# Two-layer encoder trunk with four mixer branches and mixture of experts

A Trainium2 kernel in Tile, and a series of changes to it. Each change is traced through the code, then its result is given.

Each layer runs four mixers (`gmlp`, `attention`, `mlstm`, `poolmix`) as generators, writes their outputs to `YT` in DRAM, and merges them under gates in `merge_main` before an output projection and a mixture of 16 experts. Most products with weights use a high and a low F32R part of each operand; `Weights` loads the weights through the sync queue and splits them on ScalarE and VectorE or GpSimd. Large tiles share 45 SBUF slots of tag "S", matmul outputs share eight PSUM banks of tag "P", and small tiles come from pools with their own counts. Dependencies between engines are derived from the tiles that each instruction reads and writes. The last expert is added in PSUM through a one-hot matrix `ohT`, and `finish_last` normalises the sum and stores the result.

## The kernel

This version passes the check below. Parts that the changes do not touch are left out, as marked.

~~~python
import math
from contextlib import ExitStack
import numpy as np
import concourse.bass as bass
import concourse.tile as tile
from concourse import mybir
from concourse._compat import with_exitstack
F32 = mybir.dt.float32
F32R = mybir.dt.float32r
BF = mybir.dt.bfloat16
I32 = mybir.dt.int32
AF = mybir.ActivationFunctionType
OP = mybir.AluOpType
AX = mybir.AxisListType
DEPTH = 2
S = 1024
D = 1024
MW = 256
NE = 16
CAP = 128
N_IN = 6672
ALPHA = float((2 * DEPTH) ** 0.25)
EPS = 1e-5
NEG = -1e30
RTW = 896
# ... lines 26 to 36 left out
C_ID, C_MF, C_MB, C_J, C_P, C_INV, C_EDGE = 0, 128, 256, 384, 392, 393, 395
NCONST = C_EDGE + 32
WHOLE_K = 3
def _constants():
# ... lines 41 to 68 left out
    return c, c2, t5
full = slice(None)
class Weights:
    def __init__(self, nc, slot):
        self.nc, self.slot = nc, slot
        self.p, self.raw, self.hl = [], {}, {}
        self.nload = self.nsplit = self.ndone = 0
        self.raw_max, self.prep_max, self.budget = 2, 2, 99
        self.stop = self.hold = 1 << 30
        self.pool, self.whole = set(), set()
    def add(self, shape, loads, ready=None, parts=False):
        self.p.append((shape, loads, ready, parts))
        return len(self.p) - 1
    def load(self):
        shape, loads, _, parts = self.p[self.nload]
        if parts:
            t = [self.slot(shape, F32R, "wp") for _ in loads]
            for p, (sl, ap) in zip(t, loads):
                self.nc.sync.dma_start(p[sl].bitcast(F32), ap)
            self.raw[self.nload] = tuple(t)
            self.nload += 1
            return
        t = self.slot(shape, F32, "wraw")
        for sl, ap in loads:
            self.nc.sync.dma_start(t[sl], ap)
        self.raw[self.nload] = t
        self.nload += 1
    def can_load(self):
        if self.nload >= min(len(self.p), self.stop):
            return False
        r = self.p[self.nload][2]
        return r is None or r()
    def loads(self):
        while (self.can_load() and self.nload - self.nsplit < self.raw_max
               and self.nload + self.nsplit - 2 * self.ndone < self.budget):
            self.load()
    def split(self):
        i = self.nsplit
        shape = self.p[i][0]
        raw = self.raw.pop(i)
        if i in self.whole or self.p[i][3]:
            self.hl[i] = raw
            self.nsplit += 1
            return
        hi = self.slot(shape, F32R, "whi")
        lo = self.slot(shape, F32R, "wlo")
        self.nc.scalar.copy(hi, raw)
        (self.nc.gpsimd if i in self.pool else self.nc.vector).tensor_tensor(lo, raw, hi.bitcast(F32), op=OP.subtract)
        self.hl[i] = (hi, lo)
        self.nsplit += 1
    def step(self):
        if self.nsplit < min(self.nload, self.hold) and self.nsplit - self.ndone < self.prep_max:
            self.split()
        self.loads()
    def get(self, i):
        while self.nsplit <= i:
            if self.nload == self.nsplit:
                assert self.can_load()
                self.load()
            self.split()
        return self.hl[i]
    def done(self, i):
        self.hl.pop(i)
        self.ndone += 1
@with_exitstack
def tile_encoder_trunk(ctx: ExitStack, tc: tile.TileContext, I, out, dbg=None, depth=DEPTH):
    nc = tc.nc
    sp = ctx.enter_context(tc.tile_pool(name="slots", bufs=45))
    io = ctx.enter_context(tc.tile_pool(name="io", bufs=1))
    hp_ = ctx.enter_context(tc.tile_pool(name="half", bufs=3))
    cp = ctx.enter_context(tc.tile_pool(name="const", bufs=1))
    sm = ctx.enter_context(tc.tile_pool(name="small", bufs=2))
    ps = ctx.enter_context(tc.tile_pool(name="psum", bufs=8, space=bass.MemoryType.PSUM))
    dp = ctx.enter_context(tc.tile_pool(name="dram", bufs=1, space=bass.MemoryType.DRAM))
    ctx.enter_context(tc.manual_schedule())
    def slot(shape, dtype=F32, name="s"):
        return sp.tile(shape, dtype, tag="S", name=name)
    def half(shape, dtype=F32, name="h"):
        return hp_.tile(shape, dtype, tag="H", name=name)
    def bank(name="pt"):
        return ps.tile([128, 512], F32, tag="P", name=name)
    def dram(shape, name):
        return dp.tile(shape, F32, name=name)
    W = Weights(nc, slot)
    cst = cp.tile([128, NCONST], F32, name="cst")
# ... lines 154 to 156 left out
    ones = cp.tile([128, 128], F32, name="ones")
    nc.gpsimd.memset(ones, 1.0)
    mhalf = cp.tile([128, 32], F32, name="mhalf")
    nc.gpsimd.memset(mhalf, -0.5)
    tri_b = cp.tile([128, 128], BF, name="tri_b")
    iota_b = cp.tile([128, 128], BF, name="iota_b")
    ones_b = cp.tile([128, 128], BF, name="ones_b")
    nc.gpsimd.memset(ones_b, 1.0)
    aux = cp.tile([128, 8, NE, 5], BF, name="aux")
    pw_bd = cp.tile([128, 2, 128], F32, name="pw_bd")
# ... lines 167 to 174 left out
    def toeplitz():
        t5 = slot([33, RTW], F32, "t5")
        nc.gpsimd.dma_start(t5, I["t5"])
        rb = cp.tile([33, 4], F32, name="rb")
        nc.gpsimd.memset(rb[32:33, :], 1.0)
        nc.gpsimd.dma_start(rb[0:32, :], I["rel_bias"])
        for h in range(4):
            tb = slot([128, RTW], F32, "tb")
            for c0, n in ((0, 383), (384, 511)):
                p = bank()
                nc.tensor.matmul(p[:, :n], rb[:, h:h + 1].to_broadcast([33, 128]), t5[:, c0:c0 + n],
                                 start=True, stop=True)
                nc.scalar.copy(tb[:, c0:c0 + n], p[:, :n])
            for c0, n in ((0, 383), (384, 511)):
                nc.gpsimd.dma_start(RT[h][:, c0:c0 + n], tb[:, c0:c0 + n])
    def toep(dst, h, off, n):
        nc.gpsimd.dma_start(dst, bass.AP(tensor=RT.tensor, offset=RT.offset + h * 128 * RTW + off + 127,
                                         ap=[[RTW - 1, 128], [1, n]]))
    RT = dram([4, 128, RTW], "RT")
    GD = [dram([4, 8, 128, S], f"GD{l}") for l in range(depth)]
    YT = [[dram([2, 2, 128, S], f"YT{l}_{n}") for n in range(4)] for l in range(depth)]
    VD = [dram([S, MW], f"VD{l}") for l in range(depth)]
    QK = [[dram([128, 2, S], f"QK{l}_{i}") for i in range(2)] for l in range(depth)]
    CO = [dram([128, 8, MW], f"CO{l}") for l in range(depth)]
    RD = [dram([16, 2, 2, 128], f"RD{l}") for l in range(depth)]
    AN = [dram([S, 8], f"AN{l}") for l in range(depth)]
    BN = [dram([S, 8], f"BN{l}") for l in range(depth)]
    X1 = [dram([S, D], f"X1{l}") for l in range(depth)]
    XA = [dram([S, D], f"XA{l}") for l in range(depth)]
    XN = [dram([S, D], f"XN{l}") for l in range(depth)]
    names = {}
    col = {"au": 0, "av": 256, "bq": 512, "bk": 768, "bv": 1024, "cq": 1280, "ck": 1536, "cv": 1792,
           "co": 2048, "ig": 2304, "dx": 2320, "gate": 2576}
    ydone = set()
    P_ORDER = ["av", "au", "bv", "cv", "co", "cq", "ck", "dx", "bq", "bk"]
    FORM_B = {"cq", "ck", "dx", "bq", "bk"}
    BR = [0, 3, 2, 1]
    def add_pieces(l):
        w = I["w_in"][l]
        def cols(c0, n, k0=0, k1=8):
            return w[128 * k0:128 * k1, c0:c0 + n].rearrange("(k p) n -> p k n", p=128)
        for nm in P_ORDER:
            c0 = col[nm]
            if nm in FORM_B:
                names[l, nm] = [W.add([128, 8, 128], [(full, cols(c0 + 128 * ct, 128))]) for ct in range(2)]
            elif nm == "bv":
                names[l, nm] = [(k0, k1, W.add([128, k1 - k0, 272],
                                               [((full, full, slice(0, 256)), cols(c0, 256, k0, k1)),
                                                ((full, full, slice(256, 272)), cols(col["ig"], 16, k0, k1))]))
                                for k0, k1 in ((0, 3), (3, 6), (6, 8))]
            else:
                names[l, nm] = [(k0, k0 + 4, W.add([128, 4, 256], [(full, cols(c0, 256, k0, k0 + 4))]))
                                for k0 in (0, 4)]
        for n in range(4):
            for dt in range(8):
                names[l, "g", n, dt] = W.add([128, 8, 128], [(full, cols(col["gate"] + n * D + dt * 128, 128))])
        for n in BR:
            for k in range(2):
                names[l, "wb", n, k] = W.add([128, S], [(full, I["w_branch"][l, n, 128 * k:128 * k + 128, :])])
                names[l, "ys", n, k] = W.add([128, S], [(full, YT[l][n][k, i]) for i in range(2)],
                                             ready=(lambda l=l, n=n: (l, n) in ydone), parts=True)
        def rows(nm, src):
            for k in range(8):
                names[nm + (k,)] = W.add([128, D], [(full, src[128 * k:128 * k + 128, :])])
        rows((l, "wo"), I["w_out"][l])
        rows((l, "w1", 0), I["w_e1"][l, 0])
        rows((l, "w3", 0), I["w_e3"][l, 0])
        for e in range(1, NE):
            rows((l, "w1", e), I["w_e1"][l, e])
            rows((l, "w2", e - 1), I["w_e2"][l, e - 1])
            rows((l, "w3", e), I["w_e3"][l, e])
        rows((l, "w2", NE - 1), I["w_e2"][l, NE - 1])
        W.whole.update(names[l, "w1", e, WHOLE_K] for e in range(NE))
    sides, posts, lows = [], [], []
    def side_step(q=sides):
# ... lines 250 to 274 left out
    def drain_sides():
        while sides or posts or lows:
            assert any(side_all()) or not sides
    def mm3(p, sh, sl, mh, ml, first, last):
        nc.tensor.matmul(p, sh, mh, start=first, stop=False)
        nc.tensor.matmul(p, sh, ml, start=False, stop=False)
        nc.tensor.matmul(p, sl, mh, start=False, stop=last)
    def bcast_row(dst, src, off, n, eng=None):
        (eng or nc.sync).dma_start(dst, bass.AP(tensor=src.tensor, offset=src.offset + off,
                                                  ap=[[0, 128], [1, n]]))
    def layer_vectors(l, BB=None, early=False):
        b = I["b_in"]
        if BB is None:
            BB = slot([128, 784], F32, "BB")
# ... lines 289 to 291 left out
        BC = slot([128, 512], F32, "BC")
        RV = slot([76, 128], F32, "RV")
        def rows(r0, n, src, off):
            nc.sync.dma_start(RV[r0:r0 + n, :], bass.AP(tensor=src.tensor, offset=src.offset + off,
                                                          ap=[[128, n], [1, 128]]))
# ... lines 297 to 309 left out
        GB = cp.tile([128, 520], F32, name="GB")
# ... lines 311 to 316 left out
        wr = cp.tile([128, 8, NE], F32, name="wr")
        nc.sync.dma_start(wr, I["w_router"][l].rearrange("(k p) e -> p k e", p=128))
        return dict(BB=BB, BC=BC, GB=GB, RV=RV, wsr=wsr, wr=wr)
    def late_vectors(L):
# ... lines 321 to 323 left out
        CV = cp.tile([128, 76], F32, name="CV")
        nc.vector.tensor_copy(CV, p[:, 0:76])
        CVh = cp.tile([128, 32], F32, name="CVh")
# ... lines 327 to 334 left out
    def alloc_xt():
        return [[[slot([128, 2, 512], F32R, f"x{part}{hf}{i}") for i in range(4)] for hf in range(2)]
                for part in "hl"]
    def xt_cols(X, k, c0, n):
        hf, c = divmod(c0, 512)
        return X[hf][k // 2][:, k % 2, c:c + n]
# ... lines 341 to 353 left out
    def ln_stats(z, eps):
        st = sm.tile([128, 2, 6], F32, name="st")
# ... lines 356 to 358 left out
    def ln_mv(st, eps):
        mv = sm.tile([128, 4], F32, name="mv", bufs=4)
        nc.vector.bn_aggr(mv[:, 0:2], st.rearrange("p a b -> p (a b)"))
        nc.vector.tensor_scalar(mv[:, 2:3], mv[:, 1:2], eps, None, op0=OP.add)
        nc.gpsimd.tensor_tensor(mv[:, 3:4], mv[:, 2:3], mhalf[:, 0:1], op=OP.pow)
        return mv
    def ln_apply(zs, mv, g, b, o, spread=1):
        if spread:
            nc.vector.scalar_tensor_tensor(mv[:, 2:3], mv[:, 0:1], -1.0, mv[:, 3:4], op0=OP.mult, op1=OP.mult)
        for hf in range(2):
            ns = slice(512 * hf, 512 * hf + 512)
            if spread and hf >= 2 - spread:
                nc.scalar.activation(o[:, ns], zs[hf], AF.Identity, scale=mv[:, 3:4], bias=mv[:, 2:3])
                nc.gpsimd.tensor_tensor(o[:, ns], o[:, ns], g[:, ns], op=OP.mult)
                nc.gpsimd.tensor_tensor(o[:, ns], o[:, ns], b[:, ns], op=OP.add)
            else:
                nc.vector.scalar_tensor_tensor(o[:, ns], zs[hf], mv[:, 0:1], g[:, ns], op0=OP.subtract, op1=OP.mult)
                nc.vector.scalar_tensor_tensor(o[:, ns], o[:, ns], mv[:, 3:4], b[:, ns], op0=OP.mult, op1=OP.add)
    def halves(x):
        return [x[:, 0:512], x[:, 512:1024]]
    def pair(shape, name, dtype=F32):
        return [slot(shape, dtype, f"{name}{i}") for i in range(2)]
    def transposes_to(yt, src, hf):
        for ct in range(2):
            p = bank("py")
            for k in range(4):
                nc.tensor.transpose(p[:, 128 * k:128 * k + 128], src[:, k, 128 * ct:128 * ct + 128], ident)
            nc.scalar.copy(yt[ct][:, 512 * hf:512 * hf + 512], p)
        yield
    def store_y(l, n, yt):
        for ct in range(2):
            yh, yl = slot([128, S], F32R, "yh"), yt[ct].bitcast(F32R)
            nc.scalar.copy(yh, yt[ct])
            nc.vector.tensor_tensor(yl, yt[ct], yh.bitcast(F32), op=OP.subtract)
            nc.gpsimd.dma_start(YT[l][n][ct, 0], yh.bitcast(F32))
            nc.gpsimd.dma_start(YT[l][n][ct, 1], yt[ct])
            del yh, yl
        ydone.add((l, n))
    def gmlp(l, L, T):
        u, v = T.pop("u"), T.pop("v")
        st = sm.tile([128, 8, 6], F32, name="gst", bufs=1)
        mv = sm.tile([128, 8, 2], F32, name="gmv", bufs=1)
        for t in range(8):
            nc.vector.bn_stats(st[:, t, :], v[t // 4][:, t % 4, :])
            nc.vector.bn_aggr(mv[:, t, :], st[:, t, :])
            if t % 4 == 3:
                yield
        ve = sm.tile([128, 8, 2], F32, name="gve", bufs=1)
        nc.vector.tensor_scalar(ve[:, :, 0], mv[:, :, 1], EPS, None, op0=OP.add)
        nc.gpsimd.tensor_tensor(ve[:, :, 1], ve[:, :, 0], mhalf[:, 0:8], op=OP.pow)
        yield
        for t in range(8):
            vt = v[t // 4][:, t % 4, :]
            nc.vector.tensor_scalar(vt, vt, mv[:, t, 0:1], ve[:, t, 1:2], op0=OP.subtract, op1=OP.mult)
            nc.vector.tensor_tensor(vt, vt, L["GB"][:, 0:256], op=OP.mult)
            if t % 4 == 3:
# ... lines 415 to 432 left out
    def poolmix(l, L, T):
        X2 = T.pop("dx")
        CV = L["CV"]
        yt = pair([128, S], "yd")
        for ct in range(2):
            X = X2[ct]
            A, B = slot([128, 1040], F32, "pa"), slot([128, 1040], F32, "pb")
# ... lines 440 to 449 left out
            C = slot([128, S], F32, "pc")
# ... lines 451 to 466 left out
    def attention(l, L, T):
        qT, kT = T.pop("bq"), T.pop("bk")
        vd = VD[l]
        def rows(r0, ap):
            return bass.AP(tensor=vd.tensor, offset=vd.offset + r0 * MW, ap=ap)
        VA = pair([128, 4, MW], "VA")
# ... lines 473 to 479 left out
        OT = [pair([128, S], f"OT{i}") for i in range(2)]
        MS = sm.tile([128, 16, 4, 2], F32, name="MS", tag="u1", bufs=1)
# ... lines 482 to 484 left out
        def late():
            VB.extend(pair([128, 4, MW], "VB"))
            for kt in range(2):
                nc.gpsimd.dma_start(VB[kt], rows(512 * kt, [[4 * MW, 128], [1, 4 * MW]]))
            biasB.extend(pair([128, 2, 384], "biasB"))
            for h in range(4):
                toep(biasB[h // 2][:, h % 2, :], h, 384, 384)
        def qk(u):
            SL = slot([128, 4, 256], F32, "SL")
            pb = [bank("sq"), bank("sq")]
            k0, k1 = (64 if u == 0 else 0), (192 if u == 7 else 256)
            for h in range(4):
                pr, po = h // 2, 64 * (h % 2)
                if u < 8:
                    ql = qT[pr][po:po + 64, 128 * u:128 * u + 128]
                    kr = kT[pr][po:po + 64, 128 * u - 64 + k0:128 * u - 64 + k1]
                else:
                    hf, r = divmod(u - 8, 4)
                    ql = qT[pr][po:po + 64, 512 * hf + r:512 * hf + 512:4]
                    kr = kT[pr][po:po + 64, r:S:4]
                nc.tensor.matmul(pb[h % 2][:, 256 * pr + k0:256 * pr + k1], ql, kr,
                                 start=True, stop=True)
            for h in range(4):
                if u < 8:
                    bi = biasA[:, h, k0:k1]
                else:
                    hf = (u - 8) // 4
                    bi = biasB[h // 2][:, h % 2, 128 * (1 - hf):128 * (1 - hf) + 256]
                nc.vector.tensor_tensor_reduce(
                    out=SL[:, h, k0:k1], in0=pb[h % 2][:, 256 * (h // 2) + k0:256 * (h // 2) + k1], in1=bi,
                    scale=1.0, scalar=-3.0e38, op0=OP.add, op1=OP.max, accum_out=MS[:, u, h, 0:1])
            st[u] = (SL, k0, k1)
        def ex(u):
            SL, k0, k1 = st[u]
            NM = sm.tile([128, 4], F32, name="NM")
            nc.vector.tensor_scalar(NM, MS[:, u, :, 0], -1.0, None, op0=OP.mult)
            if k0 > 0:
                nc.gpsimd.memset(SL[:, :, 0:k0], 0.0)
            if k1 < 256:
                nc.gpsimd.memset(SL[:, :, k1:256], 0.0)
            for h in range(4):
                nc.scalar.activation(SL[:, h, k0:k1], SL[:, h, k0:k1], AF.Exp, bias=NM[:, h:h + 1],
                                     accum_out=MS[:, u, h, 1:2])
        def tr(u):
            SL, k0, k1 = st[u]
            PT = slot([128, 4, 2, 128], F32, "PT")
            for hp in range(2):
                p = bank("ptr")
                for a in range(2):
                    for kt in range(2):
                        nc.tensor.transpose(p[:, 256 * a + 128 * kt:256 * a + 128 * kt + 128],
                                            SL[:, 2 * hp + a, 128 * kt:128 * kt + 128], ident)
                pv = p.rearrange("p (a k q) -> p a k q", a=2, k=2)
                if hp == 0:
                    nc.scalar.copy(PT[:, 0:2], pv)
                else:
                    nc.vector.tensor_copy(PT[:, 2:4], pv)
            st[u] = PT
        def pvm(u):
            PT = st.pop(u)
            p = bank("pv")
            for h in range(4):
                pr, po = h // 2, 64 * (h % 2)
                for kt in range(2):
                    if u < 8:
                        j = (u + kt) % 8
                        vl = VA[j // 4][:, j % 4, 64 * h:64 * h + 64]
                    else:
                        vl = VB[kt][:, (u - 8) % 4, 64 * h:64 * h + 64]
                    nc.tensor.matmul(p[po:po + 64, 128 * pr:128 * pr + 128], vl, PT[:, h, kt, :],
                                     start=(kt == 0), stop=(kt == 1))
            uu = u % 8
            for pr in range(2):
                nc.scalar.copy(OT[u // 8][pr][:, 128 * uu:128 * uu + 128], p[:, 128 * pr:128 * pr + 128])
        for i in range(16 + 3):
            if 0 <= i - 3 < 16:
                pvm(i - 3)
            if 0 <= i - 2 < 16:
                tr(i - 2)
            if i < 16:
                qk(i)
            if 0 <= i - 1 < 16:
                ex(i - 1)
            yield
            if i == 5:
                late()
            yield
            if i == 10:
                nc.gpsimd.dma_start(AN[l].rearrange("(a q) e -> q a e", q=128),
                                    MS[:, 0:8].rearrange("p a h e -> p a (h e)"))
        del qT, kT, VA, VB, biasA, biasB
        nc.gpsimd.dma_start(BN[l].rearrange("(f i r) e -> i f (r e)", f=2, r=4),
                            MS[:, 8:16].rearrange("p (f r) h e -> p f (r h e)", f=2))
        OS = sm.tile([128, 16, 4, 2], F32, name="OS", tag="u2", bufs=1)
# ... lines 579 to 584 left out
        E = half([128, 4, 16, 4], F32, "attE")
        nc.vector.tensor_tensor(E[:, 0], MS[:, :, :, 0], OS[:, :, :, 0], op=OP.max)
        nc.vector.tensor_tensor(E[:, 1], MS[:, :, :, 0], E[:, 0], op=OP.subtract)
        nc.vector.tensor_tensor(E[:, 2], OS[:, :, :, 0], E[:, 0], op=OP.subtract)
        nc.scalar.activation(E[:, 1:3], E[:, 1:3], AF.Exp)
# ... lines 590 to 596 left out
        for i in range(2):
            for hf in range(2):
                EX = slot([128, 4, 4, 64], F32, "EX")
# ... lines 600 to 619 left out
    def mlstm(l, L, T):
        CV, GB = L["CV"], L["GB"]
        IGF, VV = T.pop("igf"), T.pop("cv")
# ... lines 623 to 630 left out
        R = slot([64, 8, 128], F32, "mrows")
        LI, Z = R2[:, 0, :], R2[:, 1, :]
# ... lines 633 to 650 left out
        gm = sm.tile([64, 2], F32, name="gm", bufs=1)
# ... lines 652 to 658 left out
        cr = sm.tile([1, 5, 64], F32, name="cr", tag="u0", bufs=1)
        def dch(ap, d):
            v = ap.rearrange("o (d c h) -> o d h c", d=2, c=8)[:, d]
            return v if d == 0 else v[:, :, ::-1]
        def dhc(ap, d):
            return ap.rearrange("o (d h c) -> o d h c", d=2, c=8)[:, d]
        for d in range(2):
            for j in range(2):
                nc.vector.tensor_copy(dhc(cr[:, j], d), dch(p[0:1, 64 * j:64 * j + 64], d))
        G0, ME, GZ, MN, MP = [cr[:, i] for i in range(5)]
        def first(ap):
            return ap.rearrange("o (r c) -> o r c", c=8)[:, :, 0]
        nc.vector.tensor_copy(GZ, G0)
# ... lines 672 to 677 left out
        rr = sm.tile([1, 3, 64], F32, name="rr", bufs=1)
# ... lines 679 to 689 left out
        mg = sm.tile([64, 2], F32, name="mg", bufs=1)
        nc.vector.tensor_copy(mg, p[:64, 0:2])
        decP = sm.tile([128, 2, 8, 2], F32, name="decP", bufs=1)
# ... lines 693 to 697 left out
        MT, RR, AA, IW, EM, WS = T0, T1, T2, T3, T4, Z
# ... lines 699 to 711 left out
        CL = sm.tile([128, 4, 2, 8, 4], F32, name="CL", bufs=1)
# ... lines 713 to 744 left out
        CS = pair([128, 8, 2, 65], "CS")
# ... lines 746 to 776 left out
        HS = pair([128, 4, MW], "HS")
        st = {}
        def rload(c):
            Rb = slot([128, 2, 2, 2, 128], F32, "Rb")
            for d in range(2):
                nc.gpsimd.dma_start(Rb[:, d].rearrange("p e a s -> p (e a s)"),
                                    bass.AP(tensor=RD[l].tensor, offset=RD[l].offset + (d * 8 + c) * 512,
                                            ap=[[0, 128], [1, 512]]))
            st["r", c] = Rb
        def ea(c):
            Rb = st["r", c]
            for d in range(2):
                for h in range(4):
                    rv = Rb[:, d, h % 2, h // 2]
                    nc.vector.scalar_tensor_tensor(rv, rv, cA[:, d, c, h:h + 1], maskd[d], op0=OP.add, op1=OP.min)
            nc.scalar.activation(Rb, Rb, AF.Exp)
        def sc(c):
            p = [bank("ps"), bank("ps")]
            cs = slice(128 * c, 128 * c + 128)
            for h in range(4):
                pr, po = h // 2, 64 * (h % 2)
                nc.tensor.matmul(p[h % 2][:, 128 * pr:128 * pr + 128], kT[pr][po:po + 64, cs], qT[pr][po:po + 64, cs],
                                 start=True, stop=True)
            st["s", c] = p
        def wm(c):
            p, Rb = st.pop(("s", c)), st["r", c]
            for e in range(2):
                rv = Rb[:, :, e].rearrange("p d a s -> p d (a s)")
                nc.vector.scalar_tensor_tensor(rv, p[e][:, None, 0:256].to_broadcast([128, 2, 256]), 1.0 / 32, rv,
                                               op0=OP.mult, op1=OP.mult)
        def inter(c):
            pi = [bank("pi"), bank("pi")]
            for h in range(4):
                pr, po = h // 2, 64 * (h % 2)
                nc.tensor.matmul(pi[h % 2][:, 130 * pr:130 * pr + 130],
                                 qT[pr][po:po + 64, 128 * c:128 * c + 128],
                                 CS[pr][po:po + 64, c].rearrange("p d e -> p (d e)"), start=True, stop=True)
            N = half([128, 2, 4, 65], F32, "N")
            for e in range(2):
                nc.scalar.copy(N[:, :, e:4:2, :], pi[e][:, 0:260].rearrange("p (a d e) -> p d a e", a=2, d=2))
            nc.vector.tensor_tensor(N, N, cIW[:, :, c, :][:, :, :, None].to_broadcast([128, 2, 4, 65]), op=OP.mult)
            st["n", c] = N
        def pvm(c):
            Rb, N = st.pop(("r", c)), st["n", c]
            for d in range(2):
                p = bank("po")
                for h in range(4):
                    nc.tensor.matmul(p[:, 65 * h:65 * h + 65], Rb[:, d, h % 2, h // 2], VV[c // 4][:, c % 4, h, :],
                                     start=True, stop=True)
                nc.vector.tensor_tensor(N[:, d], N[:, d], p[:, 0:260].rearrange("p (h e) -> p h e", h=4), op=OP.add)
        def hn(c):
            N = st.pop(("n", c))
            dn = sm.tile([128, 2, 4], F32, name="dn")
            den = N[:, :, :, 64]
            nc.vector.scalar_tensor_tensor(dn, den, -1.0, den, op0=OP.mult, op1=OP.max)
            nc.vector.tensor_tensor(dn, dn, cEM[:, :, c, :], op=OP.max)
            nc.vector.reciprocal(dn, dn)
            nc.vector.tensor_tensor(N[:, :, :, 0:64], N[:, :, :, 0:64],
                                    dn[:, :, :, None].to_broadcast([128, 2, 4, 64]), op=OP.mult)
            nc.vector.tensor_tensor(HS[c // 4][:, c % 4].rearrange("p (h e) -> p h e", h=4), N[:, 0, :, 0:64],
                                    N[:, 1, :, 0:64], op=OP.add)
        rload(0)
        rload(1)
        yield
        for i in range(8 + 3):
            if 0 <= i - 2 < 8:
                pvm(i - 2)
            if 0 <= i - 1 < 8:
                inter(i - 1)
            if i < 8:
                ea(i)
                sc(i)
                if i + 2 < 8:
                    rload(i + 2)
            yield
            if 0 <= i - 1 < 8:
                wm(i - 1)
            yield
            if 0 <= i - 3 < 8:
                hn(i - 3)
            yield
        del qT, kT, qk, CS, VV
        co = pair([128, 4, MW], "co")
        for hf in range(2):
            nc.gpsimd.dma_start(co[hf], CO[l][:, 4 * hf:4 * hf + 4, :])
        yield
        yt = pair([128, S], "yc")
        for hf in range(2):
            H = HS[hf]
            hs = H.rearrange("p c (h e) -> p (c h) e", e=64)
            mu = sm.tile([128, 16], F32, name="mu")
            va = sm.tile([128, 2, 16], F32, name="va")
            SQ = slot([128, 16, 64], F32, "SQ")
            nc.vector.tensor_reduce(mu, hs, axis=AX.X, op=OP.add)
            nc.vector.tensor_scalar(mu, mu, 1.0 / 64, None, op0=OP.mult)
            nc.vector.tensor_tensor(hs, hs, mu[:, :, None].to_broadcast([128, 16, 64]), op=OP.subtract)
            nc.scalar.activation(SQ, hs, AF.Square)
            yield
# ... lines 875 to 885 left out
    def mixers_main(l, L, T, XT, rows):
        BB, BC = L.pop("BB"), L.pop("BC")
# ... lines 888 to 961 left out
        IGF = sm.tile([128, 2, 2, 8, 4], F32, name="IGF", bufs=1)
# ... lines 963 to 973 left out
        VV = pair([128, 4, 4, 65], "VV")
# ... lines 975 to 1032 left out
    def out_split(MG, t):
        ts = slice(128 * (t % 4), 128 * (t % 4) + 128)
        mh, ml = slot([128, 8, 128], F32R, "mh"), slot([128, 8, 128], F32R, "ml")
        for k in range(4):
            m, ks = MG[k][t // 4][:, :, ts], slice(2 * k, 2 * k + 2)
            nc.scalar.copy(mh[:, ks], m)
            (nc.gpsimd if t > 2 else nc.vector).tensor_tensor(ml[:, ks], m, mh[:, ks].bitcast(F32), op=OP.subtract)
        return mh, ml
    def merge_main(l, MG, first):
        gl = {}
        order = [(n, hf, d2) for n in BR for hf in range(2) for d2 in range(4)]
        def gload(i):
            if i < len(order):
                n, hf, d2 = order[i]
                gl[i] = slot([128, 2, 512], F32, "gl")
                nc.sync.dma_start(gl[i], GD[l][n, 2 * d2:2 * d2 + 2, :, 512 * hf:512 * hf + 512]
                                  .rearrange("d p s -> p d s"))
        gload(0)
        gload(1)
        for i, (n, hf, d2) in enumerate(order):
            gload(i + 2)
            if i == len(order) - 4:
                first.append(out_split(MG, 0))
            ws = [W.get(names[l, "wb", n, k]) + W.get(names[l, "ys", n, k]) for k in range(2)]
            hs = slice(512 * hf, 512 * hf + 512)
            for a in range(2):
                cs = slice(128 * (2 * d2 + a), 128 * (2 * d2 + a) + 128)
                p = bank("pm")
                for k in range(2):
                    wh, wl, yh, yl = ws[k]
                    mm3(p, wh[:, cs], wl[:, cs], yh[:, hs], yl[:, hs], k == 0, k == 1)
                m, g = MG[d2][hf][:, a, :], gl[i][:, a, :]
                if n == BR[0]:
                    nc.vector.scalar_tensor_tensor(m, g, 1.0, p, op0=OP.add, op1=OP.mult)
                else:
                    nc.vector.scalar_tensor_tensor(g, g, 1.0, p, op0=OP.add, op1=OP.mult)
                    (nc.gpsimd if a == 0 or n != BR[-1] else nc.vector).tensor_tensor(m, m, g, op=OP.add)
            if (hf, d2) == (1, 3):
                for k in range(2):
# ... lines 1072 to 1075 left out
    def out_main(l, L, MG, xsrc, R, nxt):
        CV, gw = L["CV"], L.pop("wr")
        bw = half([128, 8, NE], F32, name="bw")
        gs = sm.tile([128, 2, NE], F32, name="gs", bufs=1)
        gc = sm.tile([128, 2, NE], F32, name="gc", bufs=1)
# ... lines 1081 to 1086 left out
        LG = pair([128, D], "lg")
# ... lines 1088 to 1127 left out
        BUDGET = {2: 26, 3: 28, 5: 31, 6: 35}
        for t in range(8):
# ... lines 1130 to 1134 left out
            st = sm.tile([128, 2, 6], F32, name="st")
# ... lines 1136 to 1167 left out
    def affinities(L, t, p, mv, R):
        AF_, gc = R[0], L["gc"]
        rs = sm.tile([128, 4 + NE], F32, name="rs")
# ... lines 1171 to 1179 left out
    def topk_stage(R, t0, t):
# ... lines 1181 to 1184 left out
        def lag():
            for _ in range(12 if len(stages) == 1 else 0):
                yield
# ... lines 1188 to 1202 left out
        def join(i, u, v, n):
            nc.vector.tensor_tensor(TB[i][:n], u[:n], v[:n, ::-1], op=OP.max)
# ... lines 1205 to 1207 left out
        TB = [tb[:, i, :] for i in range(8)]
# ... lines 1209 to 1261 left out
    def topk(l, R):
# ... lines 1263 to 1265 left out
        th = sm.tile([128, NE], F32, name="th", bufs=1)
        GE = sm.tile([128, 2, 8, NE], BF, name="GE", tag="u2", bufs=1)
        Q = half([128, 4, 8, NE], F32, "Q")
# ... lines 1269 to 1285 left out
        need = sm.tile([128, NE], F32, name="need", bufs=1)
# ... lines 1287 to 1289 left out
        pos = sm.tile([128, 8, NE], F32, name="pos", tag="u1", bufs=1)
# ... lines 1291 to 1297 left out
    def moe(l, pos, tail):
        st = {}
        def pick(e):
# ... lines 1301 to 1310 left out
            ax = sm.tile([128, 8], F32, name="ax", bufs=4)
            idx = sm.tile([128, 1], I32, name="idx", bufs=4)
# ... lines 1313 to 1324 left out
            xw = sm.tile([128, 128], F32, name="xw", tag="u2", bufs=1)
            yield from split_t(xT, [xs[:, 0:512], xs[:, 512:1024]], xw)
            st["x", e] = xT + [xw]
        def split_half(dst, src, hf, xw=None):
            p = bank("ptx")
            for k in range(4):
                nc.tensor.transpose(p[:, 128 * k:128 * k + 128], src[hf][:, 128 * k:128 * k + 128], ident)
            pv = p.rearrange("p (k s) -> p k s", k=4)
            ks = slice(4 * hf, 4 * hf + 4)
            nc.scalar.copy(dst[0][:, ks], pv)
            if xw is not None and hf == WHOLE_K // 4:
                nc.scalar.copy(xw, pv[:, WHOLE_K % 4])
            nc.vector.tensor_tensor(dst[1][:, ks], pv, dst[0][:, ks].bitcast(F32), op=OP.subtract)
# ... lines 1338 to 1388 left out
        def hidT(e):
            t = [slot([128, 8, 128], F32R, f"hT{i}") for i in range(2)]
            for _ in split_t(t, st.pop(("h", e))):
                pass
            st["t", e] = t
        def y(e):
            py = [bank("py"), bank("py")]
            yield from prod("w2", e, st.pop(("t", e)), py)
            ax, idx = st.pop(("g", e))
            ye = io.tile([128, D], F32, name="ye")
            for nf in range(2):
                nc.scalar.activation(ye[:, 512 * nf:512 * nf + 512], py[nf], AF.Copy, scale=ax[:, 6:7])
            nc.gpsimd.indirect_dma_start(out=XA[l], out_offset=bass.IndirectOffsetOnAxis(ap=idx[:, :1], axis=0),
                                         in_=ye, in_offset=None, compute_op=OP.add)
        def rows_of(ax):
            ohT = slot([128, S], F32R, "ohT")
            nc.vector.tensor_scalar(ax[:, 5:6], ax[:, 0:1], 128.0, ax[:, 1:2], op0=OP.mult, op1=OP.add)
            nc.vector.tensor_scalar(ax[:, 5:6], ax[:, 5:6], 1.0, None, op0=OP.add)
            d8 = sm.tile([128, 8], F32, name="d8")
            nc.vector.tensor_scalar(d8, cst[:, C_J:C_J + 8], -128.0, ax[:, 5:6], op0=OP.mult, op1=OP.add)
            for j in range(8):
                nc.vector.tensor_scalar(ohT[:, 128 * j:128 * j + 128], iota_b, d8[:, j:j + 1], None, op0=OP.is_equal)
            return ohT
        for i, _ in enumerate(pick(0)):
            if i >= 4:
                W.step()
        sides.append(((lambda: True), pick(1)))
        W.budget = 39
        yield from h1(0)
        yield from h3(0)
        for e in range(1, NE):
            while ("x", e) not in st:
                assert side_step()
            if e + 1 < NE:
                sides.append(((lambda: True), pick(e + 1)))
            g = h1(e)
            for _ in range(3):
                next(g)
                yield
            hidT(e - 1)
            yield from g
            if e == NE - 1:
                ohT = rows_of(st["g", e][0])
            yield from y(e - 1)
            if e == NE - 1:
                last = names[l, "w2", e, 7]
                W.pool.update(range(last + 1, last + 1 + 4))
                W.hold = last + 3
            yield from (h3 if e < NE - 1 else h3_last)(e)
        zs = {}
        def zload(t):
            zs[t] = slot([128, D], F32, "fz")
            nc.sync.dma_start(zs[t], XA[l][128 * t:128 * t + 128, :])
        more = l + 1 < depth
        for t in range(8):
            zload(t)
# ... lines 1445 to 1448 left out
            if t == 0:
                LG = pair([128, D], "lg2")
                bcast_row(LG[0], I["ln2_g"], l * D, D)
                bcast_row(LG[1], I["ln2_b"], l * D, D)
            if more and t == 1:
                bb = layer_vectors(l + 1, early=True)
        if more:
            LV[l + 1] = layer_vectors(l + 1, bb)
        ax, idx = st.pop(("g", NE - 1))
        yeh, yel = slot([128, D], F32R, "yeh"), slot([128, D], F32R, "yel")
        py = [bank("py"), bank("py")]
        hT, hid = st.pop(("t", NE - 1))
        pf = {}
        for k, _ in enumerate(prod("w2", NE - 1, hT, py)):
            if k == 1:
                split_half(hT, hid, 1)
            if k == 5:
                pf[0] = add_first(zs, 0)
            yield
        del hT, hid
        for nf in range(2):
            ns = slice(512 * nf, 512 * nf + 512)
            nc.scalar.activation(yeh[:, ns], py[nf], AF.Copy, scale=ax[:, 6:7])
            nc.vector.scalar_tensor_tensor(yel[:, ns], py[nf], ax[:, 6:7], yeh[:, ns].bitcast(F32),
                                           op0=OP.mult, op1=OP.subtract)
        W.hold = 1 << 30
        tail.extend((zs, yeh, yel, ohT, LG, pf))
    def add_first(zs, t):
        p = [bank("pf"), bank("pf")]
        for nf in range(2):
            nc.tensor.matmul(p[nf], ident, zs[t][:, 512 * nf:512 * nf + 512], start=True, stop=False,
                             skip_group_check=True)
        return p
    def add_last(tail, t, nf, p, inside):
        zs, yeh, yel, ohT = tail[:4]
        ns = slice(512 * nf, 512 * nf + 512)
        for i, y in enumerate((yeh, yel)):
            nc.tensor.matmul(p, ohT[:, 128 * t:128 * t + 128], y[:, ns], start=(i == 0 and not inside),
                             stop=(i == 1), skip_group_check=True)
        if not inside:
            nc.vector.tensor_tensor(zs[t][:, ns], zs[t][:, ns], p, op=OP.add)
    def finish(l, tail):
        zs, LG = tail[0], tail[4]
        mvs, ps_ = {}, tail[5]
        def stats(t):
            z = zs[t]
            st = sm.tile([128, 2, 6], F32, name="st")
            for nf in range(2):
                ns = slice(512 * nf, 512 * nf + 512)
                add_last(tail, t, nf, ps_[t][nf] if t in ps_ else bank("pf"), t in ps_)
                if t in ps_:
                    nc.vector.bn_stats(st[:, nf, :], ps_[t][nf])
                else:
                    nc.vector.bn_stats(st[:, nf, :], z[:, ns])
            mvs[t] = ln_mv(st, EPS / ALPHA ** 2)
            if t + 1 < 3:
                ps_[t + 1] = add_first(zs, t + 1)
        def rows(t):
            z, o = zs.pop(t), slot([128, D], F32, "fo")
            mv = mvs.pop(t)
            ln_apply(ps_.pop(t) if t in ps_ else halves(z), mv, LG[0], LG[1], o, spread=t > 0)
            nc.sync.dma_start(XN[l][128 * t:128 * t + 128, :], o)
            return o
        return rows, stats
    def finish_last(l, tail):
        zs, yeh, yel, ohT, LG, pf = tail
        pend = {}
        def act_stats(z, p):
            sa = sm.tile([128, 8], F32, name="ax", bufs=4)
            mv = sm.tile([128, 4], F32, name="mv", bufs=4)
            def both(o, a, c):
                nc.scalar.activation(sa[:, 7:8], sa[:, a:a + 1], AF.Identity, scale=c)
                nc.scalar.activation(o, sa[:, a + 1:a + 2], AF.Identity, scale=c, bias=sa[:, 7:8])
            for nf in range(2):
                nc.scalar.activation(z[:, 512 * nf:512 * nf + 512], p[nf], AF.Identity, accum_out=sa[:, nf:nf + 1])
            both(sa[:, 2:3], 0, -1.0 / D)
            for nf in range(2):
                nc.scalar.activation(z[:, 512 * nf:512 * nf + 512], p[nf], AF.Square, bias=sa[:, 2:3],
                                     accum_out=sa[:, 3 + nf:4 + nf])
            both(mv[:, 1:2], 3, 1.0 / D)
            nc.scalar.activation(mv[:, 0:1], sa[:, 2:3], AF.Identity, scale=-1.0)
            nc.gpsimd.tensor_scalar(mv[:, 2:3], mv[:, 1:2], EPS / ALPHA ** 2, None, op0=OP.add)
            nc.gpsimd.tensor_tensor(mv[:, 3:4], mv[:, 2:3], mhalf[:, 0:1], op=OP.pow)
            return mv
        for t in range(8):
            ps_ = pf.pop(t) if t in pf else add_first(zs, t)
            for nf in range(2):
                add_last(tail, t, nf, ps_[nf], True)
            if t in (1, 3, 5):
                pend[t] = (ps_, act_stats(zs[t], ps_))
            else:
                st = sm.tile([128, 2, 6], F32, name="st")
                for nf in range(2):
                    nc.vector.bn_stats(st[:, nf, :], ps_[nf])
                pend[t] = (ps_, ln_mv(st, EPS / ALPHA ** 2))
            for u in {1: (0,), 3: (1, 2), 5: (3, 4), 7: (5, 6, 7)}.get(t, ()):
                ps_, mv = pend.pop(u)
                z = zs.pop(u)
                ln_apply(ps_, mv, LG[0], LG[1], z, spread=u < 7)
                nc.sync.dma_start(out[128 * u:128 * u + 128, :], z)
    for l in range(depth):
        add_pieces(l)
    x0 = I["x"]
    def rows0():
        xs = {}
        for t in range(8):
            xs[t] = slot([128, D], F32, "x0")
            nc.sync.dma_start(xs[t], x0[128 * t:128 * t + 128, :])
            if t < 2:
                W.load()
                W.load()
            if t == 0:
                LV[0] = layer_vectors(0, early=True)
        LV[0] = layer_vectors(0, LV[0])
        return xs.pop, lambda t: None
    LV = {}
    for l in range(depth):
        T = {}
# ... lines 1567 to 1569 left out
        L = LV.pop(l)
# ... lines 1571 to 1575 left out
        XT = alloc_xt()
# ... lines 1577 to 1579 left out
        MG = [[slot([128, 2, 512], F32, f"mg{i}{hf}") for hf in range(2)] for i in range(4)]
# ... lines 1581 to 1583 left out
        AF_ = sm.tile([128, 8, NE], F32, name="aff", tag="u0", bufs=1)
        R = (AF_, half([NE, 128], F32, "TK"), [0])
# ... lines 1586 to 1605 left out
_INS = ['x', 'w_in', 'b_in', 'gm_ln_g', 'gm_ws', 'gm_bs', 'rel_bias', 'ml_conv', 'ml_fbias', 'ml_norm_g',
        'pool_w', 'pool_scale', 'w_branch', 'w_out', 'ln1_g', 'ln1_b', 'w_router', 'w_e1', 'w_e3', 'w_e2',
        'ln2_g', 'ln2_b']
def kernel(**inputs):
# ... lines 1610 to 1618 left out
    for name, a in src.items():
        arrays[f"in_{name}_dram"] = a
        args[name] = nc.dram_tensor(f"in_{name}_dram", a.shape, mybir.dt.from_np(a.dtype), kind="ExternalInput").ap()
    out = nc.dram_tensor("out_0_dram", (S, D), F32, kind="ExternalOutput").ap()
# ... lines 1623 to 1627 left out
~~~

## The check

Each version is built for the chip and then run in the instruction-level simulator with its race detector on. The run must end, and the outputs must be finite and agree with the reference within bounds. A version can fail by a data race (a PSUM bank conflict among them), a semaphore race, a deadlock, NaN or inf, wrong values, a read of memory that it has not written, or a refusal by the build. The simulator fills memory that was never written with NaN and refuses most reads of bytes that still belong to an earlier tile. Tile gives a tile its slot at its first write; tiles of one tag take their slots in the order in which the code first writes them, while other ready work may be reordered; a deadlock over slots is found when the kernel is built.

## Change 1, to the kernel above

~~~diff
--- before.py
+++ after.py
@@ -192,7 +192,7 @@
                                          ap=[[RTW - 1, 128], [1, n]]))
     RT = dram([4, 128, RTW], "RT")
     GD = [dram([4, 8, 128, S], f"GD{l}") for l in range(depth)]
-    YT = [[dram([2, 2, 128, S], f"YT{l}_{n}") for n in range(4)] for l in range(depth)]
+    YT = [[dram([2, 128, S], f"YT{l}_{n}") for n in range(4)] for l in range(depth)]
     VD = [dram([S, MW], f"VD{l}") for l in range(depth)]
     QK = [[dram([128, 2, S], f"QK{l}_{i}") for i in range(2)] for l in range(depth)]
     CO = [dram([128, 8, MW], f"CO{l}") for l in range(depth)]
@@ -231,8 +231,8 @@
         for n in BR:
             for k in range(2):
                 names[l, "wb", n, k] = W.add([128, S], [(full, I["w_branch"][l, n, 128 * k:128 * k + 128, :])])
-                names[l, "ys", n, k] = W.add([128, S], [(full, YT[l][n][k, i]) for i in range(2)],
-                                             ready=(lambda l=l, n=n: (l, n) in ydone), parts=True)
+                names[l, "ys", n, k] = W.add([128, S], [(full, YT[l][n][k])],
+                                             ready=(lambda l=l, n=n: (l, n) in ydone))
         def rows(nm, src):
             for k in range(8):
                 names[nm + (k,)] = W.add([128, D], [(full, src[128 * k:128 * k + 128, :])])
@@ -387,12 +387,7 @@
         yield
     def store_y(l, n, yt):
         for ct in range(2):
-            yh, yl = slot([128, S], F32R, "yh"), yt[ct].bitcast(F32R)
-            nc.scalar.copy(yh, yt[ct])
-            nc.vector.tensor_tensor(yl, yt[ct], yh.bitcast(F32), op=OP.subtract)
-            nc.gpsimd.dma_start(YT[l][n][ct, 0], yh.bitcast(F32))
-            nc.gpsimd.dma_start(YT[l][n][ct, 1], yt[ct])
-            del yh, yl
+            nc.gpsimd.dma_start(YT[l][n][ct], yt[ct])
         ydone.add((l, n))
     def gmlp(l, L, T):
         u, v = T.pop("u"), T.pop("v")
~~~

The change stores each mixer output in `YT` as one F32 array instead of two parts and lets `Weights.split` form the high and low parts after the load. Two things are to be checked: whether the 45 slots of tag "S" suffice when a "ys" piece takes `wraw`, `whi` and `wlo`, and whether `W.get` returns for it the pair that `merge_main` unpacks.

`load` writes one `wraw` slot for a "ys" piece, and `split` adds `whi` and `wlo`. Three slots are held until the subtraction, the last reader of `wraw`, and two until `done`. The removed path took two from the load on, and `store_y` no longer takes a `yh` slot. The term `self.nload + self.nsplit - 2 * self.ndone` counts one slot per loaded and two per prepared piece, which now fits "ys". In `merge_main` four pieces hold eight slots, a split one more, `MG` eight, `gl` three and `out_split` two. That is 22 of 45, leaving 23 for pieces loaded ahead and for tiles of the lines left out. Before its split a "ys" piece holds one slot fewer than it did, and from the split on it holds what a "wb" piece holds.

`add` is called without `parts`, so field 3 is `False`, and `whole` lists only "w1" pieces. `split` therefore ends in `self.hl[i] = (hi, lo)`. Two pairs joined by `+` match `wh, wl, yh, yl = ws[k]`. `YT[l][n][k]` is [128, S] like the slot, `store_y` writes both `ct` before `ydone.add((l, n))`, and the load depends on those stores through the DRAM tile.

Verdict: it passes the check.

Result: the version passed the check.

## Change 2, on top of change 1

This one passes the check and is taken as given; some later changes start from it.

~~~diff
--- before.py
+++ after.py
@@ -76,18 +76,11 @@
         self.raw_max, self.prep_max, self.budget = 2, 2, 99
         self.stop = self.hold = 1 << 30
         self.pool, self.whole = set(), set()
-    def add(self, shape, loads, ready=None, parts=False):
-        self.p.append((shape, loads, ready, parts))
+    def add(self, shape, loads, ready=None):
+        self.p.append((shape, loads, ready))
         return len(self.p) - 1
     def load(self):
-        shape, loads, _, parts = self.p[self.nload]
-        if parts:
-            t = [self.slot(shape, F32R, "wp") for _ in loads]
-            for p, (sl, ap) in zip(t, loads):
-                self.nc.sync.dma_start(p[sl].bitcast(F32), ap)
-            self.raw[self.nload] = tuple(t)
-            self.nload += 1
-            return
+        shape, loads, _ = self.p[self.nload]
         t = self.slot(shape, F32, "wraw")
         for sl, ap in loads:
             self.nc.sync.dma_start(t[sl], ap)
@@ -106,7 +99,7 @@
         i = self.nsplit
         shape = self.p[i][0]
         raw = self.raw.pop(i)
-        if i in self.whole or self.p[i][3]:
+        if i in self.whole:
             self.hl[i] = raw
             self.nsplit += 1
             return
@@ -552,15 +545,16 @@
             for pr in range(2):
                 nc.scalar.copy(OT[u // 8][pr][:, 128 * uu:128 * uu + 128], p[:, 128 * pr:128 * pr + 128])
         for i in range(16 + 3):
-            if 0 <= i - 3 < 16:
-                pvm(i - 3)
-            if 0 <= i - 2 < 16:
-                tr(i - 2)
             if i < 16:
                 qk(i)
             if 0 <= i - 1 < 16:
                 ex(i - 1)
             yield
+            if 0 <= i - 2 < 16:
+                tr(i - 2)
+            yield
+            if 0 <= i - 3 < 16:
+                pvm(i - 3)
             if i == 5:
                 late()
             yield
@@ -834,10 +828,6 @@
         rload(1)
         yield
         for i in range(8 + 3):
-            if 0 <= i - 2 < 8:
-                pvm(i - 2)
-            if 0 <= i - 1 < 8:
-                inter(i - 1)
             if i < 8:
                 ea(i)
                 sc(i)
@@ -846,7 +836,10 @@
             yield
             if 0 <= i - 1 < 8:
                 wm(i - 1)
-            yield
+                inter(i - 1)
+            yield
+            if 0 <= i - 2 < 8:
+                pvm(i - 2)
             if 0 <= i - 3 < 8:
                 hn(i - 3)
             yield
@@ -1046,7 +1039,7 @@
         gload(1)
         for i, (n, hf, d2) in enumerate(order):
             gload(i + 2)
-            if i == len(order) - 4:
+            if i == len(order) - 2:
                 first.append(out_split(MG, 0))
             ws = [W.get(names[l, "wb", n, k]) + W.get(names[l, "ys", n, k]) for k in range(2)]
             hs = slice(512 * hf, 512 * hf + 512)
@@ -1395,15 +1388,6 @@
                 nc.scalar.activation(ye[:, 512 * nf:512 * nf + 512], py[nf], AF.Copy, scale=ax[:, 6:7])
             nc.gpsimd.indirect_dma_start(out=XA[l], out_offset=bass.IndirectOffsetOnAxis(ap=idx[:, :1], axis=0),
                                          in_=ye, in_offset=None, compute_op=OP.add)
-        def rows_of(ax):
-            ohT = slot([128, S], F32R, "ohT")
-            nc.vector.tensor_scalar(ax[:, 5:6], ax[:, 0:1], 128.0, ax[:, 1:2], op0=OP.mult, op1=OP.add)
-            nc.vector.tensor_scalar(ax[:, 5:6], ax[:, 5:6], 1.0, None, op0=OP.add)
-            d8 = sm.tile([128, 8], F32, name="d8")
-            nc.vector.tensor_scalar(d8, cst[:, C_J:C_J + 8], -128.0, ax[:, 5:6], op0=OP.mult, op1=OP.add)
-            for j in range(8):
-                nc.vector.tensor_scalar(ohT[:, 128 * j:128 * j + 128], iota_b, d8[:, j:j + 1], None, op0=OP.is_equal)
-            return ohT
         for i, _ in enumerate(pick(0)):
             if i >= 4:
                 W.step()
@@ -1422,8 +1406,6 @@
                 yield
             hidT(e - 1)
             yield from g
-            if e == NE - 1:
-                ohT = rows_of(st["g", e][0])
             yield from y(e - 1)
             if e == NE - 1:
                 last = names[l, "w2", e, 7]
@@ -1450,7 +1432,7 @@
         if more:
             LV[l + 1] = layer_vectors(l + 1, bb)
         ax, idx = st.pop(("g", NE - 1))
-        yeh, yel = slot([128, D], F32R, "yeh"), slot([128, D], F32R, "yel")
+        yeh, yel, ohT = slot([128, D], F32R, "yeh"), slot([128, D], F32R, "yel"), slot([128, S], F32R, "ohT")
         py = [bank("py"), bank("py")]
         hT, hid = st.pop(("t", NE - 1))
         pf = {}
@@ -1459,6 +1441,13 @@
                 split_half(hT, hid, 1)
             if k == 5:
                 pf[0] = add_first(zs, 0)
+            if k == 2:
+                nc.vector.tensor_scalar(ax[:, 5:6], ax[:, 0:1], 128.0, ax[:, 1:2], op0=OP.mult, op1=OP.add)
+                nc.vector.tensor_scalar(ax[:, 5:6], ax[:, 5:6], 1.0, None, op0=OP.add)
+                d8 = sm.tile([128, 8], F32, name="d8")
+                nc.vector.tensor_scalar(d8, cst[:, C_J:C_J + 8], -128.0, ax[:, 5:6], op0=OP.mult, op1=OP.add)
+                for j in range(8):
+                    nc.vector.tensor_scalar(ohT[:, 128 * j:128 * j + 128], iota_b, d8[:, j:j + 1], None, op0=OP.is_equal)
             yield
         del hT, hid
         for nf in range(2):
~~~

## Change 3, on top of change 1

~~~diff
--- before.py
+++ after.py
@@ -106,7 +106,7 @@
         i = self.nsplit
         shape = self.p[i][0]
         raw = self.raw.pop(i)
-        if i in self.whole or self.p[i][3]:
+        if i in self.whole:
             self.hl[i] = raw
             self.nsplit += 1
             return
@@ -554,12 +554,13 @@
         for i in range(16 + 3):
             if 0 <= i - 3 < 16:
                 pvm(i - 3)
-            if 0 <= i - 2 < 16:
-                tr(i - 2)
             if i < 16:
                 qk(i)
             if 0 <= i - 1 < 16:
                 ex(i - 1)
+            yield
+            if 0 <= i - 2 < 16:
+                tr(i - 2)
             yield
             if i == 5:
                 late()
@@ -834,8 +835,6 @@
         rload(1)
         yield
         for i in range(8 + 3):
-            if 0 <= i - 2 < 8:
-                pvm(i - 2)
             if 0 <= i - 1 < 8:
                 inter(i - 1)
             if i < 8:
~~~

The change drops the `self.p[i][3]` test in `split`, moves `tr(i - 2)` behind a `yield` in `attention`, and deletes the `pvm(i - 2)` call at the head of the `mlstm` chunk loop. Two things are to be checked: whether `N` holds every term of its chunk when `hn` reads it, and whether `st[u]` holds `PT` when the `pvm` of `attention` pops it.

`inter(c)` copies two `pi` banks into `N` and scales it by `cIW`; this is the term carried in from other chunks. The term within the chunk comes from `pvm(c)`, which multiplies `Rb` with `VV` and adds `p[:, 0:260]` to `N[:, d]` for two directions. After the diff the `mlstm` loop calls `inter`, `ea`, `sc`, `rload`, `wm` and `hn`, and nothing calls this `pvm`. Over eight chunks 16 additions are missing, and the products that `wm` leaves in `Rb` have no reader. `hn` finds all 65 columns of `N` written, so no unwritten memory is read, but columns 0 to 63 and the denominator in column 64 both lack the term.

In `attention`, `qk(u)` sets `st[u]` in trip `u`, `tr(u)` replaces it with `PT` in trip `u + 2`, and `pvm(u)` pops it at the head of trip `u + 3`. A `yield` only suspends this order. Field 3 of each piece is `False`, so the dropped test changes nothing.

`HS` receives finite but incomplete sums, and the merged output carries them.

Verdict: it gives wrong values.

Result: the version gave wrong values.

~~~text
output 0 (1, 1024, 1024): relative error 5.227e-01 (under 2e-2 is asked for); farthest at (0, 68, 248): -1.1405616998672485 for 1.6393288373947144
~~~

## Change 4, on top of change 2

~~~diff
--- before.py
+++ after.py
@@ -545,6 +545,8 @@
             for pr in range(2):
                 nc.scalar.copy(OT[u // 8][pr][:, 128 * uu:128 * uu + 128], p[:, 128 * pr:128 * pr + 128])
         for i in range(16 + 3):
+            if 0 <= i - 3 < 16:
+                pvm(i - 3)
             if i < 16:
                 qk(i)
             if 0 <= i - 1 < 16:
@@ -553,8 +555,6 @@
             if 0 <= i - 2 < 16:
                 tr(i - 2)
             yield
-            if 0 <= i - 3 < 16:
-                pvm(i - 3)
             if i == 5:
                 late()
             yield
@@ -828,6 +828,8 @@
         rload(1)
         yield
         for i in range(8 + 3):
+            if 0 <= i - 1 < 8:
+                inter(i - 1)
             if i < 8:
                 ea(i)
                 sc(i)
@@ -836,7 +838,6 @@
             yield
             if 0 <= i - 1 < 8:
                 wm(i - 1)
-                inter(i - 1)
             yield
             if 0 <= i - 2 < 8:
                 pvm(i - 2)
@@ -1497,39 +1498,20 @@
     def finish_last(l, tail):
         zs, yeh, yel, ohT, LG, pf = tail
         pend = {}
-        def act_stats(z, p):
-            sa = sm.tile([128, 8], F32, name="ax", bufs=4)
-            mv = sm.tile([128, 4], F32, name="mv", bufs=4)
-            def both(o, a, c):
-                nc.scalar.activation(sa[:, 7:8], sa[:, a:a + 1], AF.Identity, scale=c)
-                nc.scalar.activation(o, sa[:, a + 1:a + 2], AF.Identity, scale=c, bias=sa[:, 7:8])
-            for nf in range(2):
-                nc.scalar.activation(z[:, 512 * nf:512 * nf + 512], p[nf], AF.Identity, accum_out=sa[:, nf:nf + 1])
-            both(sa[:, 2:3], 0, -1.0 / D)
-            for nf in range(2):
-                nc.scalar.activation(z[:, 512 * nf:512 * nf + 512], p[nf], AF.Square, bias=sa[:, 2:3],
-                                     accum_out=sa[:, 3 + nf:4 + nf])
-            both(mv[:, 1:2], 3, 1.0 / D)
-            nc.scalar.activation(mv[:, 0:1], sa[:, 2:3], AF.Identity, scale=-1.0)
-            nc.gpsimd.tensor_scalar(mv[:, 2:3], mv[:, 1:2], EPS / ALPHA ** 2, None, op0=OP.add)
-            nc.gpsimd.tensor_tensor(mv[:, 3:4], mv[:, 2:3], mhalf[:, 0:1], op=OP.pow)
-            return mv
-        for t in range(8):
-            ps_ = pf.pop(t) if t in pf else add_first(zs, t)
-            for nf in range(2):
-                add_last(tail, t, nf, ps_[nf], True)
-            if t in (1, 3, 5):
-                pend[t] = (ps_, act_stats(zs[t], ps_))
-            else:
+        for t in range(8 + 1):
+            if t < 8:
+                ps_ = pf.pop(t) if t in pf else add_first(zs, t)
+                for nf in range(2):
+                    add_last(tail, t, nf, ps_[nf], True)
                 st = sm.tile([128, 2, 6], F32, name="st")
                 for nf in range(2):
                     nc.vector.bn_stats(st[:, nf, :], ps_[nf])
                 pend[t] = (ps_, ln_mv(st, EPS / ALPHA ** 2))
-            for u in {1: (0,), 3: (1, 2), 5: (3, 4), 7: (5, 6, 7)}.get(t, ()):
-                ps_, mv = pend.pop(u)
-                z = zs.pop(u)
-                ln_apply(ps_, mv, LG[0], LG[1], z, spread=u < 7)
-                nc.sync.dma_start(out[128 * u:128 * u + 128, :], z)
+            if t >= 1:
+                ps_, mv = pend.pop(t - 1)
+                z = zs.pop(t - 1)
+                ln_apply(ps_, mv, LG[0], LG[1], z, spread=t < 8)
+                nc.sync.dma_start(out[128 * t - 128:128 * t, :], z)
     for l in range(depth):
         add_pieces(l)
     x0 = I["x"]
~~~

The change moves `pvm(i - 3)` in `attention` and `inter(i - 1)` in `mlstm` to the head of their loops, and has `finish_last` use `bn_stats` for every tile and normalise one tile behind. Two things are to be checked: whether three slots of tag "H" cover the `N` tiles live between `inter` and `hn`, and whether `ps_` and `mv` stay valid until each `ln_apply`.

`inter(c)` first writes `N` in trip `c + 1`, `pvm(c)` adds to it in trip `c + 2`, and `hn(c)` reads it last in trip `c + 3`. At the head of trip `i` the tiles of chunks `i - 3` and `i - 2` are still needed, and `inter(i - 1)` takes the third slot, since `hn(i - 4)` ran in the trip before. `hn(i - 3)` gives one back before `inter(i)` asks. The first kernel also calls `inter(i - 1)` at the head and `hn(i - 3)` at the end of a trip, so the `N` tiles live are the same as there. Two `ps` banks of `sc(i - 1)`, two `pi` and two of `sc(i)` make six of eight for this loop. In `attention`, `tr(i - 3)` stored `PT` one trip before `pvm(i - 3)` pops it.

In `finish_last` trip `t` keeps tiles `t` and `t - 1` open: four of eight banks and two of four `mv` slots. `bn_stats` reads the banks after `add_last`, and `ln_apply(ps_, mv, LG[0], LG[1], z, spread=t < 8)` is the last reader of both. It writes `z` from banks that `add_first` filled out of `z`, so that read is over. Trips 1 to 8 store tiles 0 to 7.

Verdict: it passes the check.

Result: the version passed the check.

## Change 5, on top of change 2

~~~diff
--- before.py
+++ after.py
@@ -553,8 +553,6 @@
             if 0 <= i - 2 < 16:
                 tr(i - 2)
             yield
-            if 0 <= i - 3 < 16:
-                pvm(i - 3)
             if i == 5:
                 late()
             yield
@@ -828,6 +826,8 @@
         rload(1)
         yield
         for i in range(8 + 3):
+            if 0 <= i - 1 < 8:
+                inter(i - 1)
             if i < 8:
                 ea(i)
                 sc(i)
@@ -836,7 +836,6 @@
             yield
             if 0 <= i - 1 < 8:
                 wm(i - 1)
-                inter(i - 1)
             yield
             if 0 <= i - 2 < 8:
                 pvm(i - 2)
@@ -1497,39 +1496,20 @@
     def finish_last(l, tail):
         zs, yeh, yel, ohT, LG, pf = tail
         pend = {}
-        def act_stats(z, p):
-            sa = sm.tile([128, 8], F32, name="ax", bufs=4)
-            mv = sm.tile([128, 4], F32, name="mv", bufs=4)
-            def both(o, a, c):
-                nc.scalar.activation(sa[:, 7:8], sa[:, a:a + 1], AF.Identity, scale=c)
-                nc.scalar.activation(o, sa[:, a + 1:a + 2], AF.Identity, scale=c, bias=sa[:, 7:8])
-            for nf in range(2):
-                nc.scalar.activation(z[:, 512 * nf:512 * nf + 512], p[nf], AF.Identity, accum_out=sa[:, nf:nf + 1])
-            both(sa[:, 2:3], 0, -1.0 / D)
-            for nf in range(2):
-                nc.scalar.activation(z[:, 512 * nf:512 * nf + 512], p[nf], AF.Square, bias=sa[:, 2:3],
-                                     accum_out=sa[:, 3 + nf:4 + nf])
-            both(mv[:, 1:2], 3, 1.0 / D)
-            nc.scalar.activation(mv[:, 0:1], sa[:, 2:3], AF.Identity, scale=-1.0)
-            nc.gpsimd.tensor_scalar(mv[:, 2:3], mv[:, 1:2], EPS / ALPHA ** 2, None, op0=OP.add)
-            nc.gpsimd.tensor_tensor(mv[:, 3:4], mv[:, 2:3], mhalf[:, 0:1], op=OP.pow)
-            return mv
-        for t in range(8):
-            ps_ = pf.pop(t) if t in pf else add_first(zs, t)
-            for nf in range(2):
-                add_last(tail, t, nf, ps_[nf], True)
-            if t in (1, 3, 5):
-                pend[t] = (ps_, act_stats(zs[t], ps_))
-            else:
+        for t in range(8 + 1):
+            if t < 8:
+                ps_ = pf.pop(t) if t in pf else add_first(zs, t)
+                for nf in range(2):
+                    add_last(tail, t, nf, ps_[nf], True)
                 st = sm.tile([128, 2, 6], F32, name="st")
                 for nf in range(2):
                     nc.vector.bn_stats(st[:, nf, :], ps_[nf])
                 pend[t] = (ps_, ln_mv(st, EPS / ALPHA ** 2))
-            for u in {1: (0,), 3: (1, 2), 5: (3, 4), 7: (5, 6, 7)}.get(t, ()):
-                ps_, mv = pend.pop(u)
-                z = zs.pop(u)
-                ln_apply(ps_, mv, LG[0], LG[1], z, spread=u < 7)
-                nc.sync.dma_start(out[128 * u:128 * u + 128, :], z)
+            if t >= 1:
+                ps_, mv = pend.pop(t - 1)
+                z = zs.pop(t - 1)
+                ln_apply(ps_, mv, LG[0], LG[1], z, spread=t < 8)
+                nc.sync.dma_start(out[128 * t - 128:128 * t, :], z)
     for l in range(depth):
         add_pieces(l)
     x0 = I["x"]
~~~

The change deletes the `pvm(i - 3)` call from the `attention` loop, moves `inter(i - 1)` to the head of the `mlstm` loop, and makes `finish_last` use `bn_stats` throughout, normalising one tile behind. Two things are to be checked: whether `ps_` and `mv` stay valid until each `ln_apply` in `finish_last`, and whether every column of `OT` is written before it is read.

`finish_last` opens two banks and one `mv` per tile and closes them one trip later in `ln_apply`. Four of the eight banks of tag "P" and two of the four `mv` slots are in use at most, and `z` is rewritten from banks that `add_first` has already filled. This place holds.

`OT` is four tiles of [128, 1024]. Their writer is `nc.scalar.copy(OT[u // 8][pr][:, 128 * uu:128 * uu + 128], p[:, 128 * pr:128 * pr + 128])` inside the `pvm` of `attention`: 16 units with two copies each, 32 blocks of 128 columns. The diff deletes the only call of that function, so none of the 32 blocks is written, and `st[u]` keeps a `PT` that nobody pops.

A tile receives its slot at its first write, so `OT` has no written byte of its own after the loop. `OT` is the destination of every product with `VA` and `VB`, and the combination behind the loop, whose weights `E` prepares, has to read it. That read meets bytes of the 45 shared slots that belong to other tiles, such as weights, and the simulator refuses it.

Verdict: it reads memory that it has not written, or goes out of bounds.

Result: the version read memory that it had not written, or went out of bounds.

~~~text
RuntimeError: Attempt to read data for sbuf tensor OT00_3964 (id: 291) accessed memory that's potentially conflicting with
  - wraw_5321 (line 138, id: 407)
~~~

## Change 6, on top of change 2

~~~diff
--- before.py
+++ after.py
@@ -545,6 +545,8 @@
             for pr in range(2):
                 nc.scalar.copy(OT[u // 8][pr][:, 128 * uu:128 * uu + 128], p[:, 128 * pr:128 * pr + 128])
         for i in range(16 + 3):
+            if 0 <= i - 3 < 16:
+                pvm(i - 3)
             if i < 16:
                 qk(i)
             if 0 <= i - 1 < 16:
@@ -553,8 +555,6 @@
             if 0 <= i - 2 < 16:
                 tr(i - 2)
             yield
-            if 0 <= i - 3 < 16:
-                pvm(i - 3)
             if i == 5:
                 late()
             yield
@@ -828,15 +828,17 @@
         rload(1)
         yield
         for i in range(8 + 3):
+            if 0 <= i - 1 < 8:
+                inter(i - 1)
             if i < 8:
                 ea(i)
                 sc(i)
                 if i + 2 < 8:
                     rload(i + 2)
+                inter(i)
             yield
             if 0 <= i - 1 < 8:
                 wm(i - 1)
-                inter(i - 1)
             yield
             if 0 <= i - 2 < 8:
                 pvm(i - 2)
@@ -1497,39 +1499,20 @@
     def finish_last(l, tail):
         zs, yeh, yel, ohT, LG, pf = tail
         pend = {}
-        def act_stats(z, p):
-            sa = sm.tile([128, 8], F32, name="ax", bufs=4)
-            mv = sm.tile([128, 4], F32, name="mv", bufs=4)
-            def both(o, a, c):
-                nc.scalar.activation(sa[:, 7:8], sa[:, a:a + 1], AF.Identity, scale=c)
-                nc.scalar.activation(o, sa[:, a + 1:a + 2], AF.Identity, scale=c, bias=sa[:, 7:8])
-            for nf in range(2):
-                nc.scalar.activation(z[:, 512 * nf:512 * nf + 512], p[nf], AF.Identity, accum_out=sa[:, nf:nf + 1])
-            both(sa[:, 2:3], 0, -1.0 / D)
-            for nf in range(2):
-                nc.scalar.activation(z[:, 512 * nf:512 * nf + 512], p[nf], AF.Square, bias=sa[:, 2:3],
-                                     accum_out=sa[:, 3 + nf:4 + nf])
-            both(mv[:, 1:2], 3, 1.0 / D)
-            nc.scalar.activation(mv[:, 0:1], sa[:, 2:3], AF.Identity, scale=-1.0)
-            nc.gpsimd.tensor_scalar(mv[:, 2:3], mv[:, 1:2], EPS / ALPHA ** 2, None, op0=OP.add)
-            nc.gpsimd.tensor_tensor(mv[:, 3:4], mv[:, 2:3], mhalf[:, 0:1], op=OP.pow)
-            return mv
-        for t in range(8):
-            ps_ = pf.pop(t) if t in pf else add_first(zs, t)
-            for nf in range(2):
-                add_last(tail, t, nf, ps_[nf], True)
-            if t in (1, 3, 5):
-                pend[t] = (ps_, act_stats(zs[t], ps_))
-            else:
+        for t in range(8 + 1):
+            if t < 8:
+                ps_ = pf.pop(t) if t in pf else add_first(zs, t)
+                for nf in range(2):
+                    add_last(tail, t, nf, ps_[nf], True)
                 st = sm.tile([128, 2, 6], F32, name="st")
                 for nf in range(2):
                     nc.vector.bn_stats(st[:, nf, :], ps_[nf])
                 pend[t] = (ps_, ln_mv(st, EPS / ALPHA ** 2))
-            for u in {1: (0,), 3: (1, 2), 5: (3, 4), 7: (5, 6, 7)}.get(t, ()):
-                ps_, mv = pend.pop(u)
-                z = zs.pop(u)
-                ln_apply(ps_, mv, LG[0], LG[1], z, spread=u < 7)
-                nc.sync.dma_start(out[128 * u:128 * u + 128, :], z)
+            if t >= 1:
+                ps_, mv = pend.pop(t - 1)
+                z = zs.pop(t - 1)
+                ln_apply(ps_, mv, LG[0], LG[1], z, spread=t < 8)
+                nc.sync.dma_start(out[128 * t - 128:128 * t, :], z)
     for l in range(depth):
         add_pieces(l)
     x0 = I["x"]
~~~

The change moves `pvm(i - 3)` in `attention` forward, calls `inter(i - 1)` at the head of the `mlstm` loop and `inter(i)` after `rload`, and makes `finish_last` normalise one tile behind with `bn_stats` throughout. Two things are to be checked: whether three slots of tag "H" let every `N` be written before `hn` frees one, and whether `ps_` and `mv` last until each `ln_apply`.

`inter(c)` now runs twice per chunk: as `inter(i)` in trip `c` and as `inter(i - 1)` at the head of trip `c + 1`. Each call takes a new `N` of tag "H", which has three slots. The first copy's last access is its own multiply by `cIW`, so its slot returns; `pvm(c)` and `hn(c)` use the second, until trip `c + 3`. After the head of trip 3, the slots hold the second copies of chunks 0, 1 and 2. `inter(3)` in the same trip needs a fourth.

The earliest release is `hn(0)`, in the last stage of trip 3. Its VectorE work stands behind the `cIW` multiply of `inter(3)`, and `tc.manual_schedule()` keeps each engine in the written order. That multiply waits for the ScalarE copies into `N`, the copies wait for a slot, and the slot waits for `hn(0)`. `wm(2)` is stuck there too, so two `pi` and four `ps` banks stay taken.

In `finish_last`, two open tiles use four of eight banks and two of four `mv` slots until `ln_apply`, which holds.

Verdict: it deadlocks.

Result: the version deadlocked.

~~~text
DeadlockException: Deadlock detected!
Tile N_3131 (needed by I-3132, InstTensorCopy from kernel.py::805) is waiting for a slot of tag 'H' of pool 'half' (bufs=3); all of that tag's slots are held by N_2919, N_3006, N_3103.
Tile po_3171 (needed by I-3172, InstMatmult from kernel.py::813) is waiting for a slot of tag 'P' of pool 'psum' (bufs=8); all of that tag's slots are held by pb_3137, pi_3125, pi_3126, po_3165, ps_3019, ps_3020, ps_3116, ps_3117.
If the tiles on a line above must be live at the same time, raise bufs= for their tag or give some of them another tag.
  line 1590, in kernel: with _tile.TileContext(nc) as tc:
~~~
